# A change to a kernel

A Trainium2 kernel in Tile for eight cores. Each change is traced through the code before it is run; then its result is given, and at the end why.

## The inputs

From the reference program:

~~~python
D_MODEL = 1024
BATCH = 1
SEQ = 1024
DEPTH = 1
FOX_HEADS = 8
FOX_HEAD_DIM = 64
FOX_WIDTH = FOX_HEADS * FOX_HEAD_DIM
Q_BLOCK = 128
FORGET_BIAS_INIT = 5.0
GMLP_GROUPS = 8
GMLP_GROUP_DIM = 64
GMLP_WIDTH = GMLP_GROUPS * GMLP_GROUP_DIM
GMLP_CHUNK = 128
N_EXPERTS = 32
TOP_K = 4
D_FF = D_MODEL
SWIGLU_LIMIT = 7.0
SWIGLU_ALPHA = 1.702
MOE_BLOCK = 128
PLE_DIM = 256
LN_EPS = 1e-5
DEEPNORM_ALPHA = (2.0 * DEPTH) ** 0.25
DEEPNORM_BETA = (8.0 * DEPTH) ** -0.25
OFF_Q = 0
OFF_K = OFF_Q + FOX_WIDTH
OFF_V = OFF_K + FOX_WIDTH
OFF_F = OFF_V + FOX_WIDTH
OFF_U = OFF_F + FOX_HEADS
OFF_GV = OFF_U + GMLP_WIDTH
OFF_GA = OFF_GV + GMLP_WIDTH
OFF_GB = OFF_GA + D_MODEL
D_IN_PROJ = OFF_GB + D_MODEL
SPLIT_POINTS = (OFF_K, OFF_V, OFF_F, OFF_U, OFF_GV, OFF_GA, OFF_GB)
kernel_name = 'hybrid_fox_gmlp_moe_block'
_first_inputs = setup_float32
_narrow_inputs = setup_float32
~~~

The reference program's inputs, by name, type and shape, before any split over the cores:

~~~text
x: bfloat16 [1, 1024, 1024]
p: bfloat16 [1, 1, 1024, 256]
w_in: bfloat16 [1, 1024, 4616]
b_in: bfloat16 [1, 4616]
gmlp_ln_g: bfloat16 [1, 512]
gmlp_ln_b: bfloat16 [1, 512]
w_spatial: bfloat16 [1, 8, 128, 128]
b_spatial: bfloat16 [1, 8, 128]
w_branch_a: bfloat16 [1, 512, 1024]
w_branch_b: bfloat16 [1, 512, 1024]
w_out: bfloat16 [1, 1024, 1024]
b_out: bfloat16 [1, 1024]
ln1_g: bfloat16 [1, 1024]
ln1_b: bfloat16 [1, 1024]
w_router: bfloat16 [1, 1024, 32]
b_router: bfloat16 [1, 32]
w_gate_up: bfloat16 [1, 32, 1024, 2048]
b_gate_up: bfloat16 [1, 32, 2048]
w_down: bfloat16 [1, 32, 1024, 1024]
b_down: bfloat16 [1, 32, 1024]
ln2_g: bfloat16 [1, 1024]
ln2_b: bfloat16 [1, 1024]
w_ple: bfloat16 [1, 256, 1024]
w_ple_gate: bfloat16 [1, 1024, 1024]
b_ple_gate: bfloat16 [1, 1024]
ln3_g: bfloat16 [1, 1024]
ln3_b: bfloat16 [1, 1024]
~~~

## The kernel

This version passes the check below. Parts that the changes do not touch are left out, as marked.

~~~python
import numpy as np
import ml_dtypes
import concourse.bass as bass
from concourse import mybir
from concourse.kernels.custom_comms.mesh import (tile_mesh_allgather_device, tile_mesh_alltoall_device,
                                                 tile_mesh_reducescatter_device)
from contextlib import ExitStack
ACT = mybir.ActivationFunctionType
OP = mybir.AluOpType
AX = mybir.AxisListType
BF = mybir.dt.bfloat16
F32 = mybir.dt.float32
U32 = mybir.dt.uint32
I32 = mybir.dt.int32
GROUPS = [list(range(8))]
ALPHA = 2.0 ** 0.25
EPS = 1e-5
C = 224
CO = 256
NEG = -1.0e30
BIG = 4096.0
def input_shard_spec():
    a = ("core_a", "core_b", "hbm")
    return {
        "p": (None, None, a, None),
        "w_gate_up": (None, a, None, None),
        "b_gate_up": (None, a, None),
        "w_down": (None, a, None, None),
    }
def kernel(tc, ins, outs):
    nc = tc.nc
    V, S, G, PE, SP = nc.vector, nc.scalar, nc.gpsimd, nc.tensor, nc.sync
# ... lines 33 to 62 left out
    hdr = nc.dram_tensor("own_hdr", [1024, 1024], BF)
    ydr = [nc.dram_tensor(f"own_ydr{i}", [1280, 512], BF) for i in range(2)]
    with ExitStack() as ctx:
# ... lines 66 to 69 left out
        def psA(dt=F32):
            return psum.tile([128, 512] if dt == F32 else [128, 1024], dt, tag="A", name="psA", bufs=4)
        def psB():
            return psum.tile([128, 1024], F32, tag="B", name="psB", bufs=2)
        def after(dma, inst, why):
            tc.add_manual_dep(dma.ins, inst.ins.name, mybir.DependencyInfo(mybir.DependencyClass.Sync, mybir.DependencyReason.DATA), reason=why)
        idt = con.tile([128, 256], BF, name="idt")
        SP.dma_start(out=idt[:], in_=id_d[:, :])
        ident, ones = idt[:, 0:128], idt[:, 128:256]
        wz = con.tile([128, 512], BF, name="wz")
        V.memset(wz[:], 0.25)
        def warm(n, inst=None):
            ps = psB()
            for i in range(n):
                mm = PE.matmul(ps[:, 0:512], lhsT=wz[:, 0:128], rhs=wz[:], start=True, stop=True)
                if inst is not None:
                    after(mm, inst, "array kept clocked")
        warm(9)
        cb = con.tile([128, 640 + CO], BF, name="cb")
        tri, tris = cb[:, 0:128], cb[:, 128:256]
        maskb, fours, iotab = cb[:, 384:512], cb[:, 512:640], cb[:, 640:640 + CO]
        cf = con.tile([128, 430], F32, name="cf")
        identf, trif, onesf, nhalf = cf[:, 0:128], cf[:, 128:256], cf[:, 256:384], cf[:, 384:385]
        blkt = con.tile([8, 512], BF, name="blkt")
        h1 = per.tile([128, 1024], F32, name="h1")
        ple = per.tile([128, 1024], BF, name="ple")
        gT = per.tile([32, 128], BF, name="gT")
        bdn = per.tile([32, 1024], BF, name="bdn")
        brow = per.tile([1, 2048 + 32], BF, name="brow")
        hsend = per.tile([128, 1024], BF, name="hsend")
        gpk = per.tile([128, 8, 12], F32, name="gpk")
        grecv = per.tile([128, 8, 12], F32, name="grecv")
        bgu = per.tile([128, 64], F32, name="bgu")
        l2c = per.tile([128, 2, 8], BF, name="l2c")
        lnp = {}
        lns = {}
        zt = per.tile([128, 1024], BF, name="zt")
        G.memset(zt[:], 0.0)
        def ln_stats(parts, name, eps, pl):
            st = pl.tile([128, len(parts), 6], F32, name="st" + name)
            for i, a in enumerate(parts):
                V.bn_stats(out=st[:, i, :], in_=a)
            mv = pl.tile([128, 2], F32, name="mv" + name)
            V.bn_aggr(out=mv[:], in_=st[:])
            ve = pl.tile([128, 1], F32, name="ve" + name)
            lns[name] = V.tensor_scalar(out=ve[:], in0=mv[:, 1:2], scalar1=eps, scalar2=None, op0=OP.add)
            rs = pl.tile([128, 1], F32, name="rs" + name)
            G.tensor_tensor(out=rs[:], in0=ve[:], in1=nhalf, op=OP.pow)
            return mv[:, 0:1], rs[:]
        def before(inst, first, why):
            tc.add_manual_dep(inst.ins, first.ins.name, mybir.DependencyInfo(mybir.DependencyClass.NoSync, mybir.DependencyReason.DATA), reason=why)
        def load_ln(pl, names):
            res = []
            for nme in names:
                lnp[nme] = pl.tile([128, 1024], BF, name=nme)
                res.append(SP.dma_start(out=lnp[nme][:], in_=ins[nme][0].partition_broadcast(128)))
            return res
        evn = [0]
        def evac(o, i):
            evn[0] += 1
            if evn[0] % 2:
                return V.tensor_copy(o, i)
            return S.copy(o, i)
        def transT(src, nk, name, pl, tag=None):
            pt = psA(BF)
            for k in range(nk):
                PE.transpose(pt[:, k * 128:(k + 1) * 128], src[:, k * 128:(k + 1) * 128], ident)
            o = pl.tile([128, nk, 128], BF, name=name)
            ov = o[:].rearrange("p k t -> p (k t)")
            hn = nk * 64
            S.copy(ov[:, hn:2 * hn], pt[:, hn:2 * hn])
            V.tensor_copy(ov[:, 0:hn], pt[:, 0:hn])
            return o
        wg, wu, wd = {}, {}, {}
        tag_of = lambda e: e if isinstance(e, int) else "x%d" % e[1]
        def alloc_expert(e, pl, sfx):
            wg[e] = pl.tile([128, 8, 1024], BF, tag="wg" + sfx, name=f"wg{tag_of(e)}")
            wu[e] = pl.tile([128, 8, 1024], BF, tag="wu" + sfx, name=f"wu{tag_of(e)}")
            wd[e] = pl.tile([128, 8, 1024], BF, tag="wd" + sfx, name=f"wd{tag_of(e)}")
        def load_expert(e, halves=2, src=None):
            es = e if src is None else src
            gsrc = ins["w_gate_up"][0, es].rearrange("(k p) c -> p k c", p=128)
            dsrc = ins["w_down"][0, es].rearrange("(k p) c -> p k c", p=128)
            res = []
            st = 8 // halves
            for t_, s_ in ((wg[e], gsrc[:, :, 0:1024]), (wu[e], gsrc[:, :, 1024:2048]), (wd[e], dsrc)):
                for q in range(halves):
                    res.append(SP.dma_start(out=t_[:, q * st:(q + 1) * st], in_=s_[:, q * st:(q + 1) * st]))
            return res
        with ExitStack() as c1:
            p1 = c1.enter_context(tc.sbuf_pool(name="p1", bufs=1))
            wsrc = ins["w_in"][0].rearrange("(k p) c -> p k c", p=128)
            OQ, OK_, OV, OF, OU, OGV, OGA, OGB = 0, 512, 1024, 1536, 1544, 2056, 2568, 3592
            xown = p1.tile([128, 1024], BF, name="xown")
            bcat = p1.tile([1, 449], BF, name="bcat")
            bqk = p1.tile([64, 2], BF, name="bqk")
            bqf = p1.tile([64, 2], F32, name="bqf")
            wa = p1.tile([128, 4, 1024], BF, name="wa")
            wb = p1.tile([128, 4, 1024], BF, name="wb")
            wo = p1.tile([128, 8, 1024], BF, name="wo")
            ws = p1.tile([128, 8, 128], BF, name="ws")
            wsT = p1.tile([128, 8, 128], BF, name="wsT")
            bs = p1.tile([8, 128], BF, name="bs")
            glng = p1.tile([128, 2, 512], BF, name="glng")
            wr = p1.tile([128, 8, 32], BF, name="wr")
            wple = p1.tile([128, 2, 1024], BF, name="wple")
            pown = p1.tile([128, 256], BF, name="pown")
            lnc = p1.tile([128, 2, 8], BF, name="lnc")
            bgr = p1.tile([64, 128], BF, name="bgr")
            recv1 = p1.tile([128, 8, 384], BF, name="recv1")
            vsb = p1.tile([128, 8, 64], BF, name="vsb")
            fl = p1.tile([128, 8], F32, name="fl")
            qT = p1.tile([67, 1024], BF, name="qT")
            kT = p1.tile([67, 1024], BF, name="kT")
            asend = p1.tile([128, 8, 64], BF, name="asend")
            arecv = p1.tile([128, 8, 64], BF, name="arecv")
            cA = ExitStack()
            pA = cA.enter_context(tc.sbuf_pool(name="pA", bufs=1))
            xT = pA.tile([128, 8, 1024], BF, name="xT")
            win = pA.tile([128, 8, 449], BF, name="win")
            wqk = pA.tile([128, 8, 128], BF, name="wqk")
            send1 = pA.tile([128, 8, 384], BF, name="send1")
            xs = [pA.tile([128, 1024], BF, name=f"x{j}", tag="xs", bufs=7) for j in range(8)]
            def ldx(j):
                SP.dma_start(out=xs[j][:], in_=ins["x"][0, j * 128:(j + 1) * 128, :])
            def ldw(o, n, src):
                SP.dma_start(out=win[:, :, o:o + n], in_=wsrc[:, :, bass.ds(src, n)])
                S.dma_start(out=bcat[:, o:o + n], in_=ins["b_in"][0:1, bass.ds(src, n)])
# ... lines 198 to 226 left out
            SP.dma_start(out=lnc[:, 0, :], in_=ins["ln1_g"][0].rearrange("(k p) -> p k", p=128))
            SP.dma_start(out=l2c[:, 0, :], in_=ins["ln2_g"][0].rearrange("(k p) -> p k", p=128))
            SP.dma_start(out=l2c[:, 1, :], in_=ins["ln2_b"][0].rearrange("(k p) -> p k", p=128))
            SP.dma_start(out=lnc[:, 1, :], in_=ins["ln1_b"][0].rearrange("(k p) -> p k", p=128))
            SP.dma_start(out=wa[:], in_=ins["w_branch_a"][0].rearrange("(k p) c -> p k c", p=128))
            load_ln(p1, ("ln1_g", "ln1_b"))
            V.memset(qT[64:67, :], 1.0)
            pvf = psB()
            def head_tile(j):
                pt = psA(BF)
                for k in range(8):
                    PE.transpose(pt[:, k * 128:(k + 1) * 128], xs[j][:, k * 128:(k + 1) * 128], ident)
                evac(xT[:, :, j * 128:(j + 1) * 128], pt[:].rearrange("p (k t) -> p k t", k=8))
            def vf_tile(j):
                o = pvf[:, j * 128:j * 128 + 65]
                for k in range(8):
                    PE.matmul(o, lhsT=xT[:, k, j * 128:(j + 1) * 128], rhs=win[:, k, 384:449], start=(k == 0), stop=False)
                PE.matmul(o, lhsT=ones[0:1, :], rhs=bcat[:, 384:449], start=False, stop=True)
            def qk_half(th):
                ps = psA()
                for k in range(8):
                    PE.matmul(ps[:], lhsT=wqk[:, k, :], rhs=xT[:, k, th * 512:(th + 1) * 512], start=(k == 0), stop=(k == 7))
                S.activation(out=qT[0:64, th * 512:(th + 1) * 512], in_=ps[0:64, :], func=ACT.Identity, scale=0.125, bias=bqf[:, 0:1])
                V.tensor_scalar(out=kT[0:64, th * 512:(th + 1) * 512], in0=ps[64:128, :], scalar1=bqf[:, 1:2], scalar2=None, op0=OP.add)
            head_tile(0)
# ... lines 252 to 263 left out
            ab = pA.tile([128, 8], F32, name="ab")
            V.scalar_tensor_tensor(out=ab[:], in0=fl[:], scalar=-1.0, in1=fl[:], op0=OP.mult, op1=OP.max)
            S.activation(out=ab[:], in_=ab[:], func=ACT.Exp, scale=-1.0)
            S.activation(out=ab[:], in_=ab[:], func=ACT.Ln, bias=1.0)
            rl = pA.tile([128, 8], F32, name="rl")
            V.tensor_scalar(out=rl[:], in0=fl[:], scalar1=-1.0, scalar2=0.0, op0=OP.mult, op1=OP.max)
            spl = pA.tile([128, 8], F32, name="spl")
            V.tensor_tensor(out=spl[:], in0=rl[:], in1=ab[:], op=OP.add)
            def ug_tile(j):
                ps = psA()
                for k in range(8):
                    PE.matmul(ps[:, 0:384], lhsT=xT[:, k, j * 128:(j + 1) * 128], rhs=win[:, k, 0:384], start=(k == 0), stop=False)
                PE.matmul(ps[:, 0:384], lhsT=ones[0:1, :], rhs=bcat[:, 0:384], start=False, stop=True)
                sq = pA.tile([128, 128], F32, name="sq", bufs=2)
                th = pA.tile([128, 128], F32, name="th", bufs=2)
                S.activation(out=sq[:], in_=ps[:, 0:128], func=ACT.Square, scale=0.044715 ** 0.5)
                V.scalar_tensor_tensor(out=sq[:], in0=sq[:], scalar=1.0, in1=ps[:, 0:128], op0=OP.add, op1=OP.mult)
                S.activation(out=send1[:, j, 128:384], in_=ps[:, 128:384], func=ACT.Tanh, scale=0.5)
                S.activation(out=th[:], in_=sq[:], func=ACT.Tanh, scale=0.7978845608028654)
                V.scalar_tensor_tensor(out=send1[:, j, 0:128], in0=th[:], scalar=1.0, in1=ps[:, 0:128], op0=OP.add, op1=OP.mult)
            ug_tile(0)
            pc = psA()
            PE.matmul(pc[:, 0:8], lhsT=trif, rhs=spl[:], start=True, stop=False)
            for i in range(7):
                PE.matmul(pc[:, i + 1:8], lhsT=onesf, rhs=spl[:, i:i + 1].to_broadcast([128, 7 - i]), start=False, stop=(i == 6))
            c3 = pA.tile([128, 8, 3], BF, name="c3")
            ct = pA.tile([128, 8], F32, name="ct")
# ... lines 291 to 302 left out
            def att_s(t):
                n = (t + 1) * 128
                ps = psB()
                for c0 in range(0, n, 512):
                    c1_ = min(n, c0 + 512)
                    last = c1_ == n
                    PE.matmul(ps[:, c0:c1_], lhsT=qT[:, t * 128:n], rhs=kT[:, c0:c1_], start=True, stop=not last)
                    if last:
                        PE.matmul(ps[:, t * 128:n], lhsT=ident, rhs=maskb, start=False, stop=True)
                nm = pA.tile([128, 1], F32, name="nm", bufs=2)
                V.reduce_max(out=nm[:], in_=ps[:, 0:n], axis=AX.X, negate=True)
                pb = pA.tile([128, 1024], BF, name="pb", bufs=2)
                rsum = pA.tile([128, 1], F32, name="rsum", bufs=2)
                S.activation(out=pb[:, 0:n], in_=ps[:, 0:n], func=ACT.Exp, bias=nm[:], accum_out=rsum[:])
                st_[t] = (pb, rsum)
            def att_pv(t):
                n = (t + 1) * 128
                pb, rsum = st_.pop(t)
                rinv = pA.tile([128, 1], F32, name="rinv", bufs=2)
# ... lines 322 to 325 left out
                ptb = pA.tile([128, 1024], BF, name="ptb", bufs=2)
# ... lines 327 to 337 left out
            for t in range(8):
# ... lines 339 to 342 left out
                if t == 3:
                    cc.remote_dma_broadcast_einops(recv1[:], send1[:], remote_sem=cc.sems[0], rearrange="R p S f -> S p R f")
                    cc.wait_inc(cc.sems[0], 16, acquire=[recv1[:]])
                    mk1 = p1.tile([128, 1], BF, name="mk1")
                    m_r1 = G.tensor_copy(mk1[:], recv1[:, 0, 0:1])
                marks[t] = att_pv(t)
                if t == 6:
                    before(marks[t], lns["g"], "gMLP statistics first")
                if t == 7:
                    before(marks[t], m_vn, "gMLP norm first")
                if t == 4:
                    pt = psA(BF)
# ... lines 355 to 357 left out
                if t == 5:
                    mu, rs = ln_stats([recv1[:, :, 64:128]], "g", 4 * EPS, p1)
                    vn = p1.tile([128, 8, 64], BF, name="vn")
                    vnf = p1.tile([128, 8, 64], F32, name="vnf")
# ... lines 362 to 371 left out
            mk2 = p1.tile([128, 1], BF, name="mk2")
            m_ar = G.tensor_copy(mk2[:], arecv[:, 0, 0:1])
            man.__exit__(None, None, None)
            wl = load_expert(0)
            after(wl[0], m_r1, "pace weight load")
            after(wl[1], m_ar, "pace weight load")
            for d in wl[2:5]:
                after(d, m_ar, "pace weight load")
            ps = psA()
            PE.matmul(ps[:], lhsT=bs[:], rhs=blkt[:], start=True, stop=False)
            for g in range(8):
                PE.matmul(ps[:, g * 64:(g + 1) * 64], lhsT=wsT[:, g, :], rhs=vn[:, g, :], start=False, stop=(g == 7))
            sgu = p1.tile([128, 512], BF, name="sgu")
            V.tensor_tensor(out=sgu[:].rearrange("p (g d) -> p g d", g=8), in0=ps[:].rearrange("p (g d) -> p g d", g=8), in1=recv1[:, :, 0:64], op=OP.mult)
            sguT = transT(sgu, 4, "sguT", p1)
            mb = p1.tile([128, 1024], F32, name="mb")
# ... lines 388 to 393 left out
            wrf = p1.tile([128, 8, 32], F32, name="wrf")
            G.tensor_copy(wrf[:], wr[:])
            wrg = p1.tile([128, 8, 32], F32, name="wrg")
            lncf = p1.tile([128, 2, 8], F32, name="lncf")
            G.tensor_copy(lncf[:], lnc[:])
            G.tensor_tensor(out=wrg[:], in0=wrf[:], in1=lncf[:, 0, :].unsqueeze(2).to_broadcast([128, 8, 32]), op=OP.mult)
            brf = p1.tile([1, 32], F32, name="brf")
# ... lines 401 to 406 left out
            wpg = wP.tile([128, 8, 1024], BF, name="wpg")
            psrc = ins["w_ple_gate"][0].rearrange("(k p) c -> p k c", p=128)
            d = SP.dma_start(out=wpg[:, :, 0:512], in_=psrc[:, :, 0:512])
            after(d, m_ar, "pace weight load")
            pC = c1.enter_context(tc.sbuf_pool(name="pC", bufs=1, reuse_waits="tile"))
            mg = pC.tile([128, 1024], BF, name="mg")
            ma = pC.tile([128, 1024], F32, name="ma")
            arT = transT(arecv[:].rearrange("p r d -> p (r d)"), 4, "arT", pC)
            mgT = pC.tile([128, 8, 128], BF, name="mgT")
            pss = []
            for hf in range(2):
                sl_ = slice(hf * 512, (hf + 1) * 512)
                ps = psA()
                for k in range(4):
# ... lines 421 to 424 left out
            for hf in range(2):
                pt = psA(BF)
                for k in range(4):
                    kk = hf * 4 + k
                    PE.transpose(pt[:, k * 128:(k + 1) * 128], mg[:, kk * 128:(kk + 1) * 128], ident)
                S.copy(mgT[:, hf * 4:hf * 4 + 4].rearrange("p k t -> p (k t)"), pt[:, 0:512])
            hp = pC.tile([128, 1024], F32, name="hp")
            st = pC.tile([128, 2, 6], F32, name="st1")
            for hf in range(2):
                sl_ = slice(hf * 512, (hf + 1) * 512)
                ps = psA()
                PE.matmul(ps[:], lhsT=fours[0:1, :], rhs=brow[:, sl_], start=True, stop=False)
                for k in range(8):
                    m_wo = PE.matmul(ps[:], lhsT=mgT[:, k, :], rhs=wo[:, k, sl_], start=False, stop=(k == 7))
                V.scalar_tensor_tensor(out=hp[:, sl_], in0=xown[:, sl_], scalar=4 * ALPHA, in1=ps[:], op0=OP.mult, op1=OP.add)
                V.bn_stats(out=st[:, hf, :], in_=hp[:, sl_])
            l2f = per.tile([128, 8], F32, name="l2f")
            V.tensor_copy(l2f[:], l2c[:, 0, :])
            rhi = per.tile([2, 1024], BF, name="rhi")
            rlo = per.tile([2, 1024], BF, name="rlo")
            pT = transT(pown, 2, "pT", p1)
            for hf in range(2):
                ps = psA()
                for k in range(2):
                    PE.matmul(ps[:], lhsT=pT[:, k, :], rhs=wple[:, k, hf * 512:(hf + 1) * 512], start=(k == 0), stop=(k == 1))
                S.copy(ple[:, hf * 512:(hf + 1) * 512], ps[:])
            pt = psA(BF)
            PE.transpose(pt[:, 0:64], bgr[:], ident[0:64, 0:64])
# ... lines 453 to 455 left out
            mv = pC.tile([128, 2], F32, name="mv1")
            V.bn_aggr(out=mv[:], in_=st[:])
            ve = pC.tile([128, 1], F32, name="ve1")
            V.tensor_scalar(out=ve[:], in0=mv[:, 1:2], scalar1=16 * EPS, scalar2=None, op0=OP.add)
            rs = pC.tile([128, 1], F32, name="rs1")
            G.tensor_tensor(out=rs[:], in0=ve[:], in1=nhalf, op=OP.pow)
            t1 = pC.tile([128, 1024], F32, name="t1")
            V.scalar_tensor_tensor(out=t1[:], in0=hp[:], scalar=mv[:, 0:1], in1=lnp["ln1_g"][:], op0=OP.subtract, op1=OP.mult)
            nb = pC.tile([128, 1], F32, name="nb1")
            V.scalar_tensor_tensor(out=nb[:], in0=mv[:, 0:1], scalar=-1.0, in1=rs[:], op0=OP.mult, op1=OP.mult)
            xh = pC.tile([128, 1024], F32, name="xh")
            h1T = pC.tile([128, 8, 128], F32, name="h1T")
            for hf in range(2):
                S.activation(out=xh[:, hf * 512:(hf + 1) * 512], in_=hp[:, hf * 512:(hf + 1) * 512], func=ACT.Identity, scale=rs[:], bias=nb[:])
            V.scalar_tensor_tensor(out=hsend[:], in0=t1[:], scalar=rs[:], in1=lnp["ln1_b"][:], op0=OP.mult, op1=OP.add)
            c_h1 = tc.collective(replica_groups=GROUPS, shared_outs=[hdr[:, :], grecv[:]], sems=2)
            cc = c_h1.__enter__()
            cc.remote_dma_broadcast_einops(hdr[:, :], hsend[:], remote_sem=cc.sems[0], repeat="R p f -> S (R p) f")
            for hf in range(2):
                pt = psA()
                for k in range(4):
                    kk = hf * 4 + k
                    PE.transpose(pt[:, k * 128:(k + 1) * 128], xh[:, kk * 128:(kk + 1) * 128], identf)
                S.copy(h1T[:, hf * 4:hf * 4 + 4, :].rearrange("p k t -> p (k t)"), pt[:])
            pl = psA()
            PE.matmul(pl[:, 0:32], lhsT=onesf[0:1, :], rhs=brf[:], start=True, stop=False)
            for k in range(8):
                PE.matmul(pl[:, 0:32], lhsT=h1T[:, k, :], rhs=wrg[:, k, :], start=False, stop=(k == 7))
            lg = pC.tile([128, 32], F32, name="lg")
            V.tensor_copy(lg[:], pl[:, 0:32])
            t8 = pC.tile([128, 8], F32, name="t8")
            V.max(out=t8[:], in_=lg[:])
            nm1 = pC.tile([128, 1], F32, name="nm1")
            V.tensor_scalar(out=nm1[:], in0=t8[:, 0:1], scalar1=-1.0, scalar2=None, op0=OP.mult)
            ex = pC.tile([128, 32], F32, name="ex")
            S.activation(out=ex[:], in_=lg[:], func=ACT.Exp, bias=nm1[:])
            V.tensor_copy(t8[:, 4:8], t8[:, 0:4])
            rep = pC.tile([128, 32], F32, name="rep")
            V.match_replace(out=rep[:], in_to_replace=t8[:], in_values=lg[:], imm_value=-3.0e38)
            mk = pC.tile([128, 32], F32, name="mk")
            V.tensor_tensor(out=mk[:], in0=rep[:], in1=lg[:], op=OP.not_equal)
            mkb = pC.tile([128, 32], BF, name="mkb")
            V.tensor_copy(mkb[:], mk[:])
            pp = psA()
            PE.matmul(pp[:, 0:32], lhsT=tris, rhs=mkb[:], start=True, stop=True)
            PE.matmul(pp[:, 32:64], lhsT=ones, rhs=mkb[:], start=True, stop=True)
            psr0 = psA()
            for k in range(8):
                PE.matmul(psr0[0:2, :], lhsT=l2c[:, :, k], rhs=wpg[:, k, 0:512], start=(k == 0), stop=(k == 7))
            V.tensor_tensor(out=ex[:], in0=ex[:], in1=mk[:], op=OP.mult)
            gs = pC.tile([128, 1], F32, name="gs")
# ... lines 507 to 510 left out
            rk = pC.tile([128, 32], F32, name="rk")
# ... lines 512 to 518 left out
            mk3 = per.tile([128, 1], F32, name="mk3")
            m_g = G.tensor_copy(mk3[:], grecv[:, 0, 0:1])
            after(wl[5], m_g, "pace weight load")
            V.scalar_tensor_tensor(out=h1[:], in0=t1[:], scalar=rs[:], in1=lnp["ln1_b"][:], op0=OP.mult, op1=OP.add)
        wB = ctx.enter_context(tc.sbuf_pool(name="wB", bufs=1, side="right"))
        with ExitStack() as c2:
            p5 = c2.enter_context(tc.sbuf_pool(name="p5", bufs=1))
            c2i = ExitStack()
            p2 = c2i.enter_context(tc.sbuf_pool(name="p2", bufs=1))
            pfx = [per.tile([128, 12, 4], F32, name=f"pfx{i}") for i in range(4)]
            for t_ in pfx:
                G.memset(t_[:, 0:4, :], 0.0)
            r5 = per.tile([128, 8, 4, 5], BF, name="r5")
# ... lines 532 to 535 left out
            slot = per.tile([128, 8, 4], F32, name="slot")
            V.tensor_tensor(out=slot[:], in0=grecv[:, :, 4:8], in1=pfx[3][:, 3:11, :], op=OP.add)
            V.tensor_copy(r5[:, :, :, 3], grecv[:, :, 0:4])
            V.tensor_tensor(out=r5[:, :, :, 4], in0=grecv[:, :, 0:4], in1=r5[:, :, :, 3], op=OP.subtract)
            NS = [128, C - 128]
            xg_, gd_, sx_, gl_ = {}, {}, {}, {}
            def route(e, key, pl, eng, slot=slot, xtag="xr"):
                O = pl.tile([128, 8, CO], BF, name="O", bufs=2)
                for j in range(8):
                    eng.tensor_scalar(out=O[:, j, :], in0=iotab, scalar1=slot[:, j, e:e + 1], scalar2=None, op0=OP.is_equal)
                ps = psA()
                for s in range(2):
                    for j in range(8):
                        PE.matmul(ps[:, s * 8:s * 8 + 5], lhsT=O[:, j, s * 128:(s + 1) * 128], rhs=r5[:, j, e, :], start=(j == 0), stop=(j == 7))
                iv = pl.tile([128, 2, 8], F32, name="iv", bufs=2)
                V.tensor_copy(iv[:, :, 0:5], ps[:, 0:16].rearrange("p (s c) -> p s c", s=2)[:, :, 0:5])
                idf = pl.tile([128, 2], F32, name="idf", bufs=2)
                V.scalar_tensor_tensor(out=idf[:], in0=iv[:, :, 1], scalar=128.0, in1=iv[:, :, 0], op0=OP.mult, op1=OP.add)
                ix = pl.tile([128, 2], U32, name="ix", bufs=8)
                V.tensor_copy(ix[:], idf[:])
                xr = pl.tile([128, 2, 1024], BF, tag=xtag, name="xr", bufs=2)
                for s in range(2):
                    gd_[key] = G.indirect_dma_start(out=xr[0:NS[s], s, :], out_offset=None, in_=hdr[:, :], in_offset=bass.IndirectOffsetOnAxis(ap=ix[0:NS[s], s:s + 1], axis=0))
                sf = pl.tile([128, 2], F32, name="sf", bufs=2)
                V.tensor_scalar(out=sf[:], in0=iv[:, :, 2], scalar1=-1.0, scalar2=1.0, op0=OP.mult, op1=OP.add)
                V.tensor_tensor(out=sf[:], in0=sf[:], in1=cf[:, 385:387], op=OP.mult)
                sx = pl.tile([128, 2], U32, name="sx", bufs=8)
                V.tensor_tensor(out=sx[:], in0=sf[:], in1=idf[:], op=OP.add)
                gl = pl.tile([128, 2], F32, name="gl", bufs=8)
                V.tensor_tensor(out=gl[:], in0=iv[:, :, 3], in1=iv[:, :, 4], op=OP.add)
                xg_[key], sx_[key], gl_[key] = xr, sx, gl
            fm_ = {}
            def fetch(key, pl):
                xr = xg_[key]
                xg = pl.tile([128, 8, C], BF, name="xg", bufs=2)
                for s in range(2):
                    pt = psA(BF)
                    for k in range(8):
                        PE.transpose(pt[:, k * 128:k * 128 + NS[s]], xr[0:NS[s], s, k * 128:(k + 1) * 128], ident[0:NS[s], 0:NS[s]])
                    fm_[key] = evac(xg[:, :, s * 128:s * 128 + NS[s]], pt[:].rearrange("p (k t) -> p k t", k=8)[:, :, 0:NS[s]])
                xg_[key] = xg
            fd_ = {}
            m_last = {}
            def ffn(e, key, pl, we, last=False):
                xg, sx, gl = xg_[key], sx_[key], gl_[key]
                hT = pl.tile([128, 2, 1024], BF, tag="hT", name="hT", bufs=2)
                hT = hT[:].rearrange("p a b -> p (a b)").rearrange("p (f c) -> p f c", f=8)
                for f in range(8):
                    ps = psA()
                    for k in range(8):
                        PE.matmul(ps[:, 0:C], lhsT=wg[we][:, k, f * 128:(f + 1) * 128], rhs=xg[:, k, :], start=(k == 0), stop=(k == 7))
                    for k in range(8):
                        PE.matmul(ps[:, C:2 * C], lhsT=wu[we][:, k, f * 128:(f + 1) * 128], rhs=xg[:, k, :], start=(k == 0), stop=(k == 7))
                    gg = pl.tile([128, C], BF, name="gg", bufs=3)
                    uu = pl.tile([128, C], BF, name="uu", bufs=3)
                    sg = pl.tile([128, C], BF, name="sg", bufs=3)
                    V.tensor_scalar(out=gg[:], in0=ps[:, 0:C], scalar1=bgu[:, e * 16 + f:e * 16 + f + 1], scalar2=7.0, op0=OP.add, op1=OP.min)
                    V.tensor_scalar(out=uu[:], in0=ps[:, C:2 * C], scalar1=bgu[:, e * 16 + 8 + f:e * 16 + 9 + f], scalar2=8.0, op0=OP.add, op1=OP.min)
                    S.activation(out=sg[:], in_=gg[:], func=ACT.Sigmoid, scale=1.702)
                    V.tensor_tensor(out=gg[:], in0=gg[:], in1=sg[:], op=OP.mult)
                    V.scalar_tensor_tensor(out=hT[:, f, 0:C], in0=uu[:], scalar=-6.0, in1=gg[:], op0=OP.max, op1=OP.mult)
                y = [pl.tile([128, 2, 512], BF, name=f"y{s_}", bufs=2) for s_ in range(2)]
                if last:
                    c_y = tc.collective(replica_groups=GROUPS, shared_outs=[yrecv[:, 0], yrecv[:, 1]], sems=2)
                    cc = c_y.__enter__()
                for hf in range(2):
                    for s_ in range(2):
                        ps = psA()
                        for f in range(8):
                            m_last[0] = PE.matmul(ps[0:NS[s_], :], lhsT=hT[:, f, s_ * 128:s_ * 128 + NS[s_]], rhs=wd[we][:, f, hf * 512:(hf + 1) * 512], start=(f == 0), stop=(f == 7))
                        S.activation(out=y[s_][0:NS[s_], hf], in_=ps[0:NS[s_], :], func=ACT.Copy, scale=gl[0:NS[s_], s_:s_ + 1])
                        prev = fd_.get(key) if s_ else None
                        fd_[key] = G.indirect_dma_start(out=ydr[hf][:, :], out_offset=bass.IndirectOffsetOnAxis(ap=sx[0:NS[s_], s_:s_ + 1], axis=0), in_=y[s_][0:NS[s_], hf, :], in_offset=None, compute_op=OP.add)
                        if prev is not None:
                            tc.declare_no_dep(fd_[key].ins, prev.ins, reason="slots of one expert hold different tokens")
                    if last:
                        cc.remote_dma_broadcast_einops(yrecv[:, hf], ydr[hf][0:1024, :].rearrange("(s p) f -> p s f", p=128), remote_sem=cc.sems[hf], rearrange="R p S f -> S p R f")
                if last:
                    for hf in range(2):
                        cc.wait_inc(cc.sems[hf], 16, acquire=[yrecv[:, hf]])
                    c_y.__exit__(None, None, None)
            nmx = per.tile([128, 1], F32, name="nmx")
            V.reduce_max(out=nmx[:], in_=pfx[3][:, 11, :], axis=AX.X)
            ovt = per.tile([128, 3], F32, name="ovt")
            V.tensor_scalar(out=ovt[:], in0=cf[:, 387:390], scalar1=nmx[:], scalar2=None, op0=OP.is_lt)
            ovf = per.tile([128, 1], F32, name="ovf")
            V.reduce_sum(out=ovf[:], in_=ovt[:], axis=AX.X)
            ovi = per.tile([1, 1], I32, name="ovi")
            V.tensor_copy(ovi[:], ovf[0:1, :])
            rounds = nc.values_load(ovi[0:1, 0:1], min_val=0, max_val=3)
            route(0, 0, p2, V)
            route(1, 1, p2, V)
            def rows(ps, sl_):
                S.copy(rhi[:, sl_], ps[0:2, :])
                V.tensor_tensor(out=rlo[:, sl_], in0=ps[0:2, :], in1=rhi[:, sl_], op=OP.subtract)
            rows(psr0, slice(0, 512))
            gb = per.tile([128, 8, 4], BF, name="gb")
            V.tensor_copy(gb[:], gpk[:, :, 0:4])
            pt = psA(BF)
            PE.transpose(pt[0:32, 0:128], gb[:].rearrange("p s e -> p (s e)"), ident)
            V.tensor_copy(gT[:], pt[0:32, 0:128])
            slx = per.tile([128, 8, 4], F32, name="slx")
            V.tensor_copy(slx[:], slot[:])
            with tc.If(rounds > 0):
                with tc.For_i(0, rounds):
                    V.tensor_scalar(out=slx[:], in0=slx[:], scalar1=-float(C), scalar2=None, op0=OP.add)
                    for e in range(4):
                        key = ("x", e)
                        alloc_expert(key, wB, "B")
                        load_expert(key, src=e)
                        route(e, key, p2, V, slx, "hT")
                        fetch(key, p2)
                        ffn(e, key, p2, key)
            warm(8)
            fetch(0, p2)
            alloc_expert(1, wB, "B")
            for d in load_expert(1):
                after(d, gd_[1], "pace weight load")
            d = SP.dma_start(out=wpg[:, :, 512:1024], in_=psrc[:, :, 512:1024])
            after(d, gd_[1], "pace weight load")
            h1a = p5.tile([128, 1024], F32, name="h1a")
            for hf in range(2):
                sl_ = slice(hf * 512, (hf + 1) * 512)
                ps = psA()
                PE.matmul(ps[:], lhsT=gT[:], rhs=bdn[:, sl_], start=True, stop=True)
                V.scalar_tensor_tensor(out=h1a[:, sl_], in0=h1[:, sl_], scalar=ALPHA, in1=ps[:], op0=OP.mult, op1=OP.add)
            yrecv = None
            for e in range(4):
                if e == 3:
                    yt = wA.tile([128, 8, 1024], BF, tag="wgA", name="yrecv")
                    yrecv = yt[:].rearrange("p k c -> p (k c)").rearrange("p (h r f) -> p h r f", h=2, r=8)
                ffn(e, e, p2, e, e == 3)
                if e + 1 < 4:
                    fetch(e + 1, p2)
                if e + 2 < 4:
                    route(e + 2, e + 2, p2, V)
                    alloc_expert(e + 2, wA if e % 2 == 0 else wB, "A" if e % 2 == 0 else "B")
                    load_expert(e + 2)
                if e == 1:
                    for d in load_ln(p5, ("ln2_g", "ln2_b", "ln3_g", "ln3_b")):
                        after(d, gd_[2], "pace weight load")
                    b2a = p5.tile([128, 1024], F32, name="b2a")
                    G.tensor_scalar(out=b2a[:], in0=lnp["ln2_b"][:], scalar1=ALPHA, scalar2=None, op0=OP.mult)
            c2i.close()
            p6 = c2.enter_context(tc.sbuf_pool(name="p6", bufs=1, reuse_waits="tile"))
            HV = [slice(0, 512), slice(512, 1024)]
            h2 = p6.tile([128, 1024], F32, name="h2")
            csB = p6.tile([128, 1024], F32, name="csB")
            pB = p6.tile([128, 1024], F32, name="pB")
            sel = [idt[0:2, i:i + 1].to_broadcast([2, 128]) for i in range(2)]
            ps = psA()
            for k in range(8):
                PE.matmul(ps[0:2, :], lhsT=l2c[:, :, k], rhs=wpg[:, k, 512:1024], start=(k == 0), stop=(k == 7))
            rows(ps, HV[1])
            def spread(hf):
                sl_ = HV[hf]
                ps = psB()
                PE.matmul(ps[:, 0:512], lhsT=sel[0], rhs=rhi[:, sl_], start=True, stop=False)
                PE.matmul(ps[:, 0:512], lhsT=sel[0], rhs=rlo[:, sl_], start=False, stop=True)
                PE.matmul(ps[:, 512:1024], lhsT=sel[1], rhs=rhi[:, sl_], start=True, stop=False)
                PE.matmul(ps[:, 512:1024], lhsT=sel[1], rhs=rlo[:, sl_], start=False, stop=False)
                PE.matmul(ps[:, 512:1024], lhsT=ones[0:1, :], rhs=brow[:, 1024 + hf * 512:1536 + hf * 512], start=False, stop=True)
                S.copy(csB[:, sl_], ps[:, 0:512])
                S.copy(pB[:, sl_], ps[:, 512:1024])
            st = p6.tile([128, 2, 6], F32, name="st2")
            psG = [psA(), psA()]
            hT2 = p6.tile([128, 8, 128], BF, name="hT2")
            def ysum(hf):
                sl_ = HV[hf]
                ps = psA()
                for q in range(8):
                    PE.matmul(ps[:], lhsT=ident, rhs=yrecv[:, hf, q, :], start=(q == 0), stop=(q == 7))
                V.tensor_tensor(out=h2[:, sl_], in0=h1a[:, sl_], in1=ps[:], op=OP.add)
                V.bn_stats(out=st[:, hf, :], in_=h2[:, sl_])
            def turn(hf):
                pt = psA()
                for k in range(4):
                    kk = hf * 4 + k
                    PE.transpose(pt[:, k * 128:(k + 1) * 128], h2[:, kk * 128:(kk + 1) * 128], identf)
                for k in range(4):
                    kk = hf * 4 + k
                    S.activation(out=hT2[:, kk], in_=pt[:, k * 128:(k + 1) * 128], func=ACT.Copy, scale=l2f[:, kk:kk + 1])
            def gate(hf):
                for k in range(hf * 4, hf * 4 + 4):
                    for h_, sg_ in enumerate(HV):
                        PE.matmul(psG[h_][:], lhsT=hT2[:, k, :], rhs=wpg[:, k, sg_], start=(k == 0), stop=(k == 7))
            spread(0)
            ysum(0)
            spread(1)
            turn(0)
            ysum(1)
            gate(0)
            turn(1)
            gate(1)
            mv = p6.tile([128, 2], F32, name="mv2")
            V.bn_aggr(out=mv[:], in_=st[:])
            ve = p6.tile([128, 1], F32, name="ve2")
            V.tensor_scalar(out=ve[:], in0=mv[:, 1:2], scalar1=EPS, scalar2=None, op0=OP.add)
            rs = p6.tile([128, 1], F32, name="rs2")
            G.tensor_tensor(out=rs[:], in0=ve[:], in1=nhalf, op=OP.pow)
            w2 = p6.tile([128, 1024], F32, name="w2")
            V.scalar_tensor_tensor(out=w2[:], in0=h2[:], scalar=mv[:, 0:1], in1=lnp["ln2_g"][:], op0=OP.subtract, op1=OP.mult)
            nb = p6.tile([128, 2], F32, name="nb2")
            V.scalar_tensor_tensor(out=nb[:, 0:1], in0=mv[:, 0:1], scalar=-1.0, in1=rs[:], op0=OP.mult, op1=OP.mult)
            V.tensor_scalar(out=nb[:, 1:2], in0=rs[:], scalar1=ALPHA, scalar2=None, op0=OP.mult)
            sgp = p6.tile([128, 1024], BF, name="sgp")
            pre = p6.tile([128, 1024], F32, name="pre")
            st = p6.tile([128, 2, 6], F32, name="st3")
            for hf, sl_ in enumerate(HV):
                V.scalar_tensor_tensor(out=pB[:, sl_], in0=csB[:, sl_], scalar=nb[:, 0:1], in1=pB[:, sl_], op0=OP.mult, op1=OP.add)
                V.scalar_tensor_tensor(out=pre[:, sl_], in0=psG[hf][:], scalar=rs[:], in1=pB[:, sl_], op0=OP.mult, op1=OP.add)
                S.activation(out=sgp[:, sl_], in_=pre[:, sl_], func=ACT.Sigmoid)
            V.scalar_tensor_tensor(out=w2[:], in0=w2[:], scalar=nb[:, 1:2], in1=b2a[:], op0=OP.mult, op1=OP.add)
            for hf, sl_ in enumerate(HV):
                V.tensor_tensor(out=sgp[:, sl_], in0=sgp[:, sl_], in1=ple[:, sl_], op=OP.mult)
                V.tensor_tensor(out=h2[:, sl_], in0=w2[:, sl_], in1=sgp[:, sl_], op=OP.add)
                V.bn_stats(out=st[:, hf, :], in_=h2[:, sl_])
            mv = p6.tile([128, 2], F32, name="mv3")
            V.bn_aggr(out=mv[:], in_=st[:])
            ve = p6.tile([128, 1], F32, name="ve3")
            V.tensor_scalar(out=ve[:], in0=mv[:, 1:2], scalar1=EPS, scalar2=None, op0=OP.add)
            rs = p6.tile([128, 1], F32, name="rs3")
            G.tensor_tensor(out=rs[:], in0=ve[:], in1=nhalf, op=OP.pow)
            osend = p6.tile([128, 2, 512], BF, name="osend")
            oall = p6.tile([128, 2, 8, 512], BF, name="oall")
            for hf, sl_ in enumerate(HV):
                V.scalar_tensor_tensor(out=w2[:, sl_], in0=h2[:, sl_], scalar=mv[:, 0:1], in1=lnp["ln3_g"][:, sl_], op0=OP.subtract, op1=OP.mult)
            for hf, sl_ in enumerate(HV):
                V.scalar_tensor_tensor(out=osend[:, hf], in0=w2[:, sl_], scalar=rs[:], in1=lnp["ln3_b"][:, sl_], op0=OP.mult, op1=OP.add)
            with tc.collective(replica_groups=GROUPS, shared_outs=[oall[:, 0], oall[:, 1]], sems=2) as cc:
                for hf in range(2):
                    cc.remote_dma_broadcast_einops(oall[:, hf], osend[:, hf], remote_sem=cc.sems[hf], repeat="R p f -> S p R f")
                for hf in range(2):
                    cc.wait_inc(cc.sems[hf], 16, acquire=[oall[:, hf]])
            for hf, sl_ in enumerate(HV):
                SP.dma_start(out=out[0].rearrange("(r p) d -> p r d", p=128)[:, :, sl_], in_=oall[:, hf])
~~~

## The check

Each version is built for the chip and then run in the instruction-level simulator with its race detector on. The run must end, and the outputs must be finite and agree with the reference within bounds. A version can fail by a data race, a semaphore race, a deadlock, NaN or inf, wrong values, a read of memory that it has not written, or a refusal by the build. The simulator fills memory that was never written with NaN and refuses most reads of bytes that still belong to an earlier tile. Tile gives a tile its slot at its first write; tiles of one tag take their slots in the order in which the code first writes them, while other ready work may be reordered; a deadlock over slots is found when the kernel is built.

## Change 1, to the kernel above

~~~diff
--- before.py
+++ after.py
@@ -560,11 +560,12 @@
                 V.tensor_scalar(out=sf[:], in0=iv[:, :, 2], scalar1=-1.0, scalar2=1.0, op0=OP.mult, op1=OP.add)
                 V.tensor_tensor(out=sf[:], in0=sf[:], in1=cf[:, 385:387], op=OP.mult)
                 sx = pl.tile([128, 2], U32, name="sx", bufs=8)
-                V.tensor_tensor(out=sx[:], in0=sf[:], in1=idf[:], op=OP.add)
+                m_sx[key] = V.tensor_tensor(out=sx[:], in0=sf[:], in1=idf[:], op=OP.add)
                 gl = pl.tile([128, 2], F32, name="gl", bufs=8)
                 V.tensor_tensor(out=gl[:], in0=iv[:, :, 3], in1=iv[:, :, 4], op=OP.add)
                 xg_[key], sx_[key], gl_[key] = xr, sx, gl
             fm_ = {}
+            m_sx = {}
             def fetch(key, pl):
                 xr = xg_[key]
                 xg = pl.tile([128, 8, C], BF, name="xg", bufs=2)
@@ -614,6 +615,7 @@
                     for hf in range(2):
                         cc.wait_inc(cc.sems[hf], 16, acquire=[yrecv[:, hf]])
                     c_y.__exit__(None, None, None)
+            route(0, 0, p2, V)
             nmx = per.tile([128, 1], F32, name="nmx")
             V.reduce_max(out=nmx[:], in_=pfx[3][:, 11, :], axis=AX.X)
             ovt = per.tile([128, 3], F32, name="ovt")
@@ -623,12 +625,13 @@
             ovi = per.tile([1, 1], I32, name="ovi")
             V.tensor_copy(ovi[:], ovf[0:1, :])
             rounds = nc.values_load(ovi[0:1, 0:1], min_val=0, max_val=3)
-            route(0, 0, p2, V)
             route(1, 1, p2, V)
-            def rows(ps, sl_):
-                S.copy(rhi[:, sl_], ps[0:2, :])
+            def rows(ps, sl_, first=None):
+                m_rc = S.copy(rhi[:, sl_], ps[0:2, :])
+                if first is not None:
+                    after(m_rc, first, "routing first")
                 V.tensor_tensor(out=rlo[:, sl_], in0=ps[0:2, :], in1=rhi[:, sl_], op=OP.subtract)
-            rows(psr0, slice(0, 512))
+            rows(psr0, slice(0, 512), m_sx[1])
             gb = per.tile([128, 8, 4], BF, name="gb")
             V.tensor_copy(gb[:], gpk[:, :, 0:4])
             pt = psA(BF)
@@ -683,14 +686,11 @@
             csB = p6.tile([128, 1024], F32, name="csB")
             pB = p6.tile([128, 1024], F32, name="pB")
             sel = [idt[0:2, i:i + 1].to_broadcast([2, 128]) for i in range(2)]
-            ps = psA()
-            for k in range(8):
-                PE.matmul(ps[0:2, :], lhsT=l2c[:, :, k], rhs=wpg[:, k, 512:1024], start=(k == 0), stop=(k == 7))
-            rows(ps, HV[1])
             def spread(hf):
                 sl_ = HV[hf]
                 ps = psB()
-                PE.matmul(ps[:, 0:512], lhsT=sel[0], rhs=rhi[:, sl_], start=True, stop=False)
+                m_sp = PE.matmul(ps[:, 0:512], lhsT=sel[0], rhs=rhi[:, sl_], start=True, stop=False)
+                after(m_sp, m_last[0], "experts first")
                 PE.matmul(ps[:, 0:512], lhsT=sel[0], rhs=rlo[:, sl_], start=False, stop=True)
                 PE.matmul(ps[:, 512:1024], lhsT=sel[1], rhs=rhi[:, sl_], start=True, stop=False)
                 PE.matmul(ps[:, 512:1024], lhsT=sel[1], rhs=rlo[:, sl_], start=False, stop=False)
@@ -707,11 +707,12 @@
                     PE.matmul(ps[:], lhsT=ident, rhs=yrecv[:, hf, q, :], start=(q == 0), stop=(q == 7))
                 V.tensor_tensor(out=h2[:, sl_], in0=h1a[:, sl_], in1=ps[:], op=OP.add)
                 V.bn_stats(out=st[:, hf, :], in_=h2[:, sl_])
+            m_t = {}
             def turn(hf):
                 pt = psA()
                 for k in range(4):
                     kk = hf * 4 + k
-                    PE.transpose(pt[:, k * 128:(k + 1) * 128], h2[:, kk * 128:(kk + 1) * 128], identf)
+                    m_t[hf] = PE.transpose(pt[:, k * 128:(k + 1) * 128], h2[:, kk * 128:(kk + 1) * 128], identf)
                 for k in range(4):
                     kk = hf * 4 + k
                     S.activation(out=hT2[:, kk], in_=pt[:, k * 128:(k + 1) * 128], func=ACT.Copy, scale=l2f[:, kk:kk + 1])
@@ -720,9 +721,15 @@
                     for h_, sg_ in enumerate(HV):
                         PE.matmul(psG[h_][:], lhsT=hT2[:, k, :], rhs=wpg[:, k, sg_], start=(k == 0), stop=(k == 7))
             spread(0)
+            ps = psA()
+            for k in range(8):
+                m_pr = PE.matmul(ps[0:2, :], lhsT=l2c[:, :, k], rhs=wpg[:, k, 512:1024], start=(k == 0), stop=(k == 7))
+            rows(ps, HV[1])
+            warm(2, m_pr)
             ysum(0)
             spread(1)
             turn(0)
+            warm(2, m_t[0])
             ysum(1)
             gate(0)
             turn(1)
@@ -738,6 +745,9 @@
             nb = p6.tile([128, 2], F32, name="nb2")
             V.scalar_tensor_tensor(out=nb[:, 0:1], in0=mv[:, 0:1], scalar=-1.0, in1=rs[:], op0=OP.mult, op1=OP.mult)
             V.tensor_scalar(out=nb[:, 1:2], in0=rs[:], scalar1=ALPHA, scalar2=None, op0=OP.mult)
+            for sl_ in HV:
+                S.activation(out=w2[:, sl_], in_=w2[:, sl_], func=ACT.Copy, scale=nb[:, 1:2])
+                G.tensor_tensor(out=w2[:, sl_], in0=w2[:, sl_], in1=b2a[:, sl_], op=OP.add)
             sgp = p6.tile([128, 1024], BF, name="sgp")
             pre = p6.tile([128, 1024], F32, name="pre")
             st = p6.tile([128, 2, 6], F32, name="st3")
@@ -745,7 +755,6 @@
                 V.scalar_tensor_tensor(out=pB[:, sl_], in0=csB[:, sl_], scalar=nb[:, 0:1], in1=pB[:, sl_], op0=OP.mult, op1=OP.add)
                 V.scalar_tensor_tensor(out=pre[:, sl_], in0=psG[hf][:], scalar=rs[:], in1=pB[:, sl_], op0=OP.mult, op1=OP.add)
                 S.activation(out=sgp[:, sl_], in_=pre[:, sl_], func=ACT.Sigmoid)
-            V.scalar_tensor_tensor(out=w2[:], in0=w2[:], scalar=nb[:, 1:2], in1=b2a[:], op0=OP.mult, op1=OP.add)
             for hf, sl_ in enumerate(HV):
                 V.tensor_tensor(out=sgp[:, sl_], in0=sgp[:, sl_], in1=ple[:, sl_], op=OP.mult)
                 V.tensor_tensor(out=h2[:, sl_], in0=w2[:, sl_], in1=sgp[:, sl_], op=OP.add)
~~~

### Trace

1. The hunks in order.
   - `route`: the add that writes `sx` (p2, U32 [128,2], bufs 8) is recorded in `m_sx[key]`, and `m_sx = {}` is created below the function.
   - `route(0, 0, p2, V)` moves from after `values_load` to before `nmx`.
   - `rows` gains `first`. The call on `psr0` passes `m_sx[1]`, which adds an edge on the `S.copy` into `rhi[:, 0:512]`.
   - The second projection (tag A, `l2c` by `wpg[:, k, 512:1024]`) and `rows(ps, HV[1])` leave their place before `spread`.
   - The first matmul of `spread` gains an edge on `m_last[0]`.
   - `turn` records its last transpose in `m_t[hf]`.
   - After `spread(0)` come the moved projection, `rows` and `warm(2, m_pr)`; after `turn(0)` comes `warm(2, m_t[0])`. Both warms use tag B.
   - `w2 * nb[:, 1:2] + b2a` leaves VectorE and becomes a ScalarE Copy with scale plus a GpSimd add, per half, placed earlier.

2. Names. Does `route` use `m_sx` before it exists? The function body runs only at a call, and the first call now stands after `ffn`, while `m_sx = {}` stands just before `fetch`. The name is therefore bound. `m_sx[1]` is read in `rows(psr0, slice(0, 512), m_sx[1])`, after `route(1, 1, p2, V)` sets key 1. Calls inside the `For_i` write the keys ("x", 0) to ("x", 3) and leave key 1 alone. `m_last[0]` is read in `spread`, after the loop over experts. Its last assignment is in `ffn(3, 3, ...)` at hf=1, s_=1, f=7, which lies outside the `If`, so no edge runs from a conditional block. `m_t[0]` is set by `turn(0)` one line before its use, and `m_pr` by the k=7 matmul.

3. The moved `route(0)`. Who writes its inputs? `iotab` and `cf` belong to the constant tiles, `slot` comes from `V.tensor_tensor(out=slot[:], ...)`, and columns 3 and 4 of `r5` come from the two lines under it. All are above the new call. Columns 0 to 2 of `r5` and the arrival wait of `hdr` stand in left-out lines above both the old and the new position. Nothing between the two positions (`nmx`, `ovt`, `ovf`, `ovi`, `rounds`) writes a tile that `route` reads, so the values match. The order of first writes in p2 is still route 0, then route 1: `O`, `iv`, `idf`, `xr` and `sf` use two slots each, in the same sequence. Moving it ahead of `values_load` only takes its instructions out from behind the register loads.

4. The new edge on `S.copy(rhi...)`. Can it close a cycle over PSUM tag A? `psr0` holds one of four slots until both instructions of `rows` have read it. `route(0)` and `route(1)` each write one tag A tile, read by `V.tensor_copy(iv[:, :, 0:5], ...)` and then freed. With `psr0` held, three slots remain for tiles whose readers do not need `rows`. `m_sx[1]` needs `sf` and `idf`, which need `iv`, which needs the PSUM tile of route 1. None needs `rhi` or `rlo`. The tile for `gT` is written later in code and does not stand in front of route 1. Left-out lines may hold tag A tiles between `psr0` and route 0, but a slot is taken from the free ones, so no printed line makes route 1 depend on the slot of `psr0`.

   Could the queues cross instead? On VectorE, `rlo` follows the `sx` add of route 1 in code, and the ScalarE copy waits for that add. Nothing VectorE does for route 1 waits on ScalarE's `rhi`. The wait runs one way.

5. PSUM access in `rows`. The ScalarE copy and the VectorE subtract both read `ps[0:2, :]`, in one bank and quadrant, and the Trainium skill warns that two engines reading the same bank and quadrant at once collide. The subtract also takes `in1=rhi[:, sl_]`, which the copy writes, so Tile orders the two. The extra edge only delays the copy.

6. The moved second projection. Does any reader of `rhi[:, 512:1024]` now come before its writer? The first reader outside `rows` is `spread(1)`, and the code order is `spread(0)`, projection, `rows(ps, HV[1])`, `warm`, `ysum(0)`, `spread(1)`. `spread(0)` reads only columns 0 to 511 of `rhi` and `rlo`, filled by the earlier call, plus `brow[:, 1024:1536]`. With no removed wait and the right producer first, every byte is written before it is read. The `wpg` half is loaded by the `SP.dma_start` above and Tile tracks it.

7. Tag A over the tail, in order of first write: projection, ysum(0), turn(0), ysum(1), psG[0], psG[1], turn(1). The `psA()` calls for `psG` stand earlier, but the slot is taken at the first write, in `gate(0)`. After that two slots are held to the end by `psG`, and turn(1) needs one more; four are enough. The earlier tiles are released by ScalarE or VectorE readers that do not wait on `psG`. Only `spread(0)`, on tag B, changed places with the projection, so the sequence on tag A is the old one.

8. Tag B, two slots of two banks: spread(0), warm, spread(1), warm. The warm tile is written twice and never read: `PE.matmul(ps[:, 0:512], ..., start=True, stop=True)`. Does an unread tile hold its slot for ever? Its release depends on all its accessors, here two matmuls, so it is freed when they finish; `warm(9)` and `warm(8)` already pass through the same two slots. The spread tiles are freed by `S.copy(csB...)` and `S.copy(pB...)`. For spread(1) the tiles in front are spread(0) and a warm, neither of which waits on spread(1). `wz` is set whole by `V.memset(wz[:], 0.25)`, so no NaN enters.

9. The edges on TensorE. `spread(0)` is ordered behind the last expert matmul, `warm` behind `m_pr`, the second `warm` behind `m_t[0]`. Each target is earlier in code on the same engine. Does a target depend on the matmul ordered behind it? `m_last[0]` needs `hT`, `wd` and a tag A slot; `m_pr` needs `wpg` and `l2c`; `m_t[0]` needs `h2` from `ysum(0)`. None needs tag B contents or `csB`. `spread(1)` carries the same edge, to a matmul long finished. Nor does the exchange of `yrecv` read any result of `spread`, so the cores cannot wait on each other through it.

10. The p6 tiles `csB` and `pB` lie over space p2 gave up, with `reuse_waits="tile"`. Their first writes remain ScalarE copies in `spread(0)`. The work that frees p2, ffn 3 and its scatters, does not wait on p6, and the added edge points in the same direction.

11. The split of `w2`. The old value was `w2 * nb1 + b2a`. The new one is a ScalarE pass `w2 = Copy(nb1 * w2)`, then `w2 = w2 + b2a` on GpSimd, for columns 0:512 and 512:1024. `nb[:, 1:2]` is written one line above as `rs * ALPHA`, and `w2` is written in full by the STT before `nb`. `b2a` is written whole in the e == 1 trip and lives in p5, still open. Legality: all three are F32 in SBUF, so GpSimd touches no PSUM. Copy with a [128,1] scale is the form `turn` already uses with `l2f`. In place, each output element takes its own input.

12. Ordering around step 11. ScalarE to GpSimd to VectorE runs over the same `w2` tile, so Tile sets the waits; the reader is `h2 = w2 + sgp`. Does `h2` get overwritten while still read? Its other readers are the first `w2` STT and the transposes, both tracked. The later write of `w2` for ln3 follows `mv3`, hence after `h2`. GpSimd then does `rs3`, which waits on `mv3`; the two adds sit ahead of it and need only ScalarE's Copy, so no loop appears.

13. Weighing. The riskiest new access is the delayed release of `psr0` while both routes need tag A slots. It closes on four slots with at most three held and on `V.tensor_copy(iv[:, :, 0:5], ...)`, which frees route 1 without `rhi`. The residual doubt is the left-out lines between `psr0` and `route(0)`. No stale read, missing wait or illegal operand was found, so the version is expected to pass.

Verdict before the run: it passes the check (chance of passing: 90 in 100).

### Result

The version passed the check.

## Why change 1 passed

A near version was refused by the build:

~~~text
ValueError: I-3911: Engine Pool is invalid for TensorScalarPtr instruction. Must be DVE. A scalar_tensor_tensor runs only on the Vector engine (DVE), and the compiler refuses the program. Use nc.vector.scalar_tensor_tensor
~~~

From that version to this one:

~~~diff
--- before.py
+++ after.py
@@ -747,5 +747,6 @@
             V.tensor_scalar(out=nb[:, 1:2], in0=rs[:], scalar1=ALPHA, scalar2=None, op0=OP.mult)
             for sl_ in HV:
-                G.scalar_tensor_tensor(out=w2[:, sl_], in0=w2[:, sl_], scalar=nb[:, 1:2], in1=b2a[:, sl_], op0=OP.mult, op1=OP.add)
+                S.activation(out=w2[:, sl_], in_=w2[:, sl_], func=ACT.Copy, scale=nb[:, 1:2])
+                G.tensor_tensor(out=w2[:, sl_], in0=w2[:, sl_], in1=b2a[:, sl_], op=OP.add)
             sgp = p6.tile([128, 1024], BF, name="sgp")
             pre = p6.tile([128, 1024], F32, name="pre")
~~~

The change moves the product of `w2` with `nb[:, 1:2]`, plus `b2a`, off VectorE. The place most easily broken is the fused form on GpSimd. The near version wrote `G.scalar_tensor_tensor(out=w2[:, sl_], ..., scalar=nb[:, 1:2], in1=b2a[:, sl_], ...)`, and the build refused it: "Engine Pool is invalid for TensorScalarPtr instruction. Must be DVE". The deciding rule comes from that message: a `scalar_tensor_tensor` runs only on the Vector engine.

This version replaces that one line by two. `S.activation(out=w2[:, sl_], in_=w2[:, sl_], func=ACT.Copy, scale=nb[:, 1:2])` does the per-partition multiply on ScalarE, where a `[128,1]` scale is an ordinary operand. `G.tensor_tensor(out=w2[:, sl_], in0=w2[:, sl_], in1=b2a[:, sl_], op=OP.add)` leaves GpSimd a plain two-input add, the same instruction kind as `G.tensor_tensor(out=rs[:], ..., op=OP.pow)`. All its operands are F32 in SBUF, so the Trainium skill's ban on PSUM for GpSimd is kept.

The values hold because `nb[:, 1:2]` is written just before the loop, `w2` is written in full before it, and Tile orders ScalarE, GpSimd and VectorE on the shared `w2` tile. The old VectorE line is removed, so the scaling happens once.

On a chip. No chip run of this version is shown, and a pass in the simulator leaves that open.

The trace in hindsight. The forecast was right. Step 11 decided it: it split the fused line into a ScalarE Copy with a `[128,1]` scale and a GpSimd add, and checked both for legality, though it did not say that the fused form is refused on GpSimd. Step 13 instead ranked the delayed release of `psr0` as the riskiest access; that closed too. Step 9's "Each target is earlier in code on the same engine" holds for all the TensorE edges. One step is incomplete: step 12 gives the other readers of `h2` as the first `w2` STT and the transposes, but `V.bn_stats(out=st[:, hf, :], in_=h2[:, sl_])` in `ysum` reads it too; Tile tracks that access as well, so the conclusion stands. Step 4 and the residual doubt of step 13 rested on left-out lines between `psr0` and `route(0)`, and step 3 on left-out lines for `r5` columns 0 to 2; the pass settles that no slot cycle was found at build and no unwritten read was met in the simulator.

To carry over. When a fused elementwise instruction is moved from VectorE to GpSimd, check that this instruction kind is allowed there: `scalar_tensor_tensor` is not, while a ScalarE Copy with a per-partition scale followed by a GpSimd `tensor_tensor` add was accepted.
